# A change to a kernel

A Trainium2 kernel in raw Bass. Each change is traced through the code before it is run; then its result is given, and at the end why.

## The inputs

From the reference program:

~~~python
D_MODEL = 1024
BATCH = 1
SEQ = 512
DEPTH = 1
CHUNK = 64
HEAD_DIM = 64
D_MIX = D_MODEL
N_MIXERS = 4
D_GROUP = D_MIX // N_MIXERS
POOL_WINDOWS = (2, 4, 8, 16)
POOL_GROUPS = len(POOL_WINDOWS)
POOL_CH = D_GROUP // POOL_GROUPS
B_HEADS = D_GROUP // HEAD_DIM
B_LEFT_CHUNKS = 8
B_BAND = (B_LEFT_CHUNKS + 1) * CHUNK
REL_CLIP = 128
C_HEADS = D_GROUP // HEAD_DIM
C_KV_HEADS = 2
C_GRP = C_HEADS // C_KV_HEADS
C_WINDOW = 128
C_WIN_CHUNKS = C_WINDOW // CHUNK
C_BAND = C_WIN_CHUNKS * CHUNK
SGU_GROUPS = 4
SGU_CH = D_GROUP // SGU_GROUPS
SGU_LEN = 128
IN_WIDTHS = (D_GROUP,
             D_GROUP, D_GROUP, D_GROUP,
             C_HEADS * HEAD_DIM, C_KV_HEADS * HEAD_DIM, C_KV_HEADS * HEAD_DIM,
             D_GROUP, D_GROUP)
D_IN = sum(IN_WIDTHS)
IN_SPLITS = [int(s) for s in np.cumsum(IN_WIDTHS)[:-1]]
PEER_HEADS = 8
N_KEYS = 128
N_EXPERTS = N_KEYS * N_KEYS
PEER_TOPK = 16
D_QUERY = 256
D_SUBKEY = D_QUERY // 2
PEER_BLOCK = 128
LN_EPS = 1e-5
NEG = -1e30
def setup_inputs(seed: int = 0) -> dict:
    key = jax.random.key(seed)
    ks = jax.random.split(key, 24)
    nrm = lambda k, shape, s: jax.random.normal(k, shape, jnp.float32) * s
    L = DEPTH
    return {
        "x": nrm(ks[0], (BATCH, SEQ, D_MODEL), 1.0),
        "ln_in_g": 1.0 + nrm(ks[1], (D_MODEL,), 0.02),
        "ln_in_b": nrm(ks[2], (D_MODEL,), 0.02),
        "w_in": nrm(ks[3], (L, D_MODEL, D_IN), D_MODEL ** -0.5),
        "w_out": nrm(ks[4], (L, D_MIX, D_MODEL), D_MIX ** -0.5 * BETA),
        "pool_lin": nrm(ks[5], (L, POOL_GROUPS, POOL_CH, POOL_CH), POOL_CH ** -0.5),
        "pool_scale": 1.0 + nrm(ks[6], (L, D_GROUP), 0.1),
        "rel_bias": nrm(ks[7], (L, B_HEADS, 2 * REL_CLIP + 1), 0.3),
        "sinks": nrm(ks[8], (L, C_HEADS), 0.5),
        "sgu_ln_g": 1.0 + nrm(ks[9], (L, D_GROUP), 0.02),
        "sgu_ln_b": nrm(ks[10], (L, D_GROUP), 0.02),
        "sgu_w": nrm(ks[11], (L, SGU_GROUPS, SGU_LEN, SGU_LEN), SGU_LEN ** -0.5),
        "sgu_b": 1.0 + nrm(ks[12], (L, SGU_GROUPS, SGU_LEN), 0.01),
        "ln1_g": 1.0 + nrm(ks[13], (L, D_MODEL), 0.02),
        "ln1_b": nrm(ks[14], (L, D_MODEL), 0.02),
        "peer_wq": nrm(ks[15], (L, D_MODEL, PEER_HEADS * D_QUERY), D_MODEL ** -0.5),
        "peer_keys": nrm(ks[16], (L, PEER_HEADS, 2, N_KEYS, D_SUBKEY), D_SUBKEY ** -0.5),
        "expert_u": nrm(ks[17], (L, N_EXPERTS, D_MODEL), D_MODEL ** -0.5),
        "expert_v": nrm(ks[18], (L, N_EXPERTS, D_MODEL), BETA),
        "ln2_g": 1.0 + nrm(ks[19], (L, D_MODEL), 0.02),
        "ln2_b": nrm(ks[20], (L, D_MODEL), 0.02),
    }
def setup_inputs(seed=0):
    import zlib
    import numpy as np
    out = dict(_drawn_inputs(seed))
    spreads = {}
    factors = {'sinks': 19.925,
     'sgu_ln_g': 16.424,
     'sgu_ln_b': 10.895,
     'sgu_b': 15.246,
     'ln2_g': 22.858,
     'ln2_b': 23.714,
     'rel_bias': 2.915}
    for name, (base, spread) in spreads.items():
        noise = np.random.default_rng([zlib.crc32(name.encode()), seed]).standard_normal(out[name].shape)
        drawn = base * np.exp(spread * noise) if base else spread * noise
        out[name] = __import__('jax').numpy.asarray(drawn.astype(out[name].dtype))
    for name, factor in factors.items():
        out[name] = (out[name] * factor).astype(out[name].dtype)
    return out
~~~

## The kernel

This version passes the check below. Parts that the changes do not touch are left out, as marked.

~~~python
from contextlib import ExitStack
import numpy as np
import concourse.bass as bass
from concourse import mybir
F32 = mybir.dt.float32
F32R = mybir.dt.float32r
BF16 = mybir.dt.bfloat16
U32 = mybir.dt.uint32
ALU = mybir.AluOpType
ACT = mybir.ActivationFunctionType
AX = mybir.AxisListType
P = 128
T = 512
D = 1024
TB = T // P
DC = D // P
GROUP = 256
DH = 64
HEADS = 4
CHUNK = 64
POOL_WINDOWS = (2, 4, 8, 16)
REL_CLIP = 128
ALPHA = 2.0 ** 0.25
EPS = 1e-5
NEG = -1e30
SCALE = DH ** -0.5
LOWEST = -3.0e38
PH = 8
TOPK = 16
NKEYS = 128
NHZ = 2 * PH
NSEL = PH * TOPK
TOKENS = 16
QUARTERS = TOKENS // 4
WSTEPS = P // TOKENS
TILES = NKEYS
UNROLL = 4
STEPS = TILES // UNROLL
GROUP_JOBS = 2 * TB
AHEAD = TILES // 2
BEFORE_W = (4, 10, 10, 8)
AHEAD_AT = tuple(sum(BEFORE_W[:b + 1]) + WSTEPS * b for b in range(TB))
SLOTS_BANK = 4
PIECES = 8
CH_CHUNKS = 9
A0, BQ0, BK0, CQ0, CK0 = 0, 2, 4, 6, 8
TOK0 = CH_CHUNKS * P
BV0, CV0, DU0, DV0 = 0, 256, 384, 640
TOKW = 896
C_HEAD_AT = (0, 2, 1, 3)
BANKS = 6
WQ_SLOTS = 3
def attention_tiles():
    tiles = []
    for h in range(HEADS):
        for qb in range(TB):
            tiles.append(("b", h, qb, list(range(qb + 1))))
            tiles.append(("c", h, qb, list(range(max(0, qb - 1), qb + 1))))
    return tiles
ATT = attention_tiles()
NATT = len(ATT)
SCORE_ORDER = [("x1T", 0), ("x1T", 1), ("sc", 0), ("x1T", 2), ("sc", 1), ("x1T", 3), ("sc", 2), ("sc", 3)]
def psum_jobs():
    jobs = []
    for tb in range(TB):
        jobs += [(("xT", tb, half), "act") for half in range(2)]
    for c in range(CH_CHUNKS):
        jobs.append((("hT", c), "act" if c % 2 else "dve"))
        if c == 3:
            jobs += [(("bias", i), "dve") for i in range(2)]
    for tb in range(TB):
        jobs += [(("vals", tb), "dve"), (("gates", tb), "act")]
    for n in range(NATT + 2):
        if n < NATT:
            jobs.append((("S", n), "dve"))
        if 1 <= n <= NATT:
            jobs.append((("PT", n - 1), "act"))
        if n >= 2:
            jobs.append((("PV", n - 2), "dve"))
        if n < NATT:
            jobs.append((("M", n // 2, n % 2), "act" if n % 2 else "dve"))
    jobs += [(("pool", c), "act") for c in range(2)]
    jobs += [(("sgu", tb), "dve") for tb in range(TB)]
    jobs += [(("mixT", c), "act") for c in range(6)]
    for tb in range(TB):
        jobs += [(("out", tb, half), "dve") for half in range(2)]
    for what, tb in SCORE_ORDER:
        jobs += [((what, tb, g), "act") for g in range(2 if what == "x1T" else 4)]
    return jobs
JOBS = psum_jobs()
assert sum(BEFORE_W) + WSTEPS * TB == AHEAD
assert UNROLL == 4 and BEFORE_W[0] == 4 and all(n % 2 == 0 for n in BEFORE_W)
JOB_AT = {name: n for n, (name, _) in enumerate(JOBS)}
def need(eng, semaphore, value):
    if not isinstance(value, int) or value > 0:
        eng.wait_ge(semaphore, value)
def evacuations(upto):
    return {e: sum(1 for _, x in JOBS[:upto] if x == e) for e in ("act", "dve")}
def hybrid_layer(nc, x, w_in, w_out, pool_lin, pool_scale, rel_ext, sinks, sgu_ln_g, sgu_ln_b, sgu_wT,
                 sgu_bT, ln_in_g, ln_in_b, ln1_g, ln1_b, ln2_g, ln2_b, wq_keys, expert_uT, expert_v,
                 identity_c, flip_c, alibi_c, inv_count_c, iota_c, w_dram, g_dram, out):
    with ExitStack() as ctx:
        def sb(name, shape, dt=F32):
            return ctx.enter_context(nc.sbuf_tensor(name, shape, dt))
        def sem(name):
            return ctx.enter_context(nc.semaphore(name))
# ... lines 107 to 113 left out
        row = sb("row", [P, 8, 4])
        small = sb("small", [P, 16])
        pool_scale_sb = sb("pool_scale_sb", [P, 2])
        sink_sb = sb("sink_sb", [P, HEADS])
        sgu_b_sb = sb("sgu_b_sb", [P, HEADS])
        with ExitStack() as low:
            arena_w = low.enter_context(nc.sbuf_tensor("arena_w", [P, DC * 2048], F32))
            w_in_sb = arena_w[:, :].rearrange("p (c n) -> p c n", c=DC)
            score_w = w_in_sb
            with ExitStack() as front:
                def fb(name, shape, dt=F32):
                    return front.enter_context(nc.sbuf_tensor(name, shape, dt))
                w_out_sb = fb("w_out_sb", [P, DC, D])
                mix_tok = fb("mix_tok", [P, TB, 2 * GROUP])
                ln_vectors = fb("ln_vectors", [P, 4, D])
                lnv = [ln_vectors[:, i, :] for i in range(4)]
                alibi = fb("alibi", [P, HEADS, 256])
                xT = fb("xT", [P, DC, T])
                hT = fb("hT", [P, CH_CHUNKS, T])
                ht = fb("ht", [P, TB, TOKW])
                bias_b = fb("bias_b", [P, HEADS, 256])
                s_sb = fb("s_sb", [P, 2, T])
                pT_sb = fb("pT_sb", [P, 2, T])
                pool_lin_sb = fb("pool_lin_sb", [P, 2, DH])
                inv_count = fb("inv_count", [P, 2, 16])
            mixT = xT
            wq_ring = xT[:, :, :].rearrange("p c t -> p (c t)")[:, 0:WQ_SLOTS * (D + NKEYS)]\
                .rearrange("p (s n) -> p s n", s=WQ_SLOTS)
            flip = pT_sb[:, 0, 0:P]
            sgu_w_sb = lnv[0][:, 0:HEADS * P].rearrange("p (g t) -> p g t", g=HEADS)
            lnv_sgu = lnv[0][:, 512:1024].rearrange("p (i n) -> p i n", i=2)
            with ExitStack() as route:
                def rb(name, shape, dt=F32):
                    return route.enter_context(nc.sbuf_tensor(name, shape, dt))
                rb("x_halves", [P, 2, DC, T])
                wbuf = rb("wbuf", [P, TILES, P])
                cand = rb("cand", [P, PH * TOPK * TOPK])
                topv_t = rb("topv_t", [P, NHZ * TOPK])
                topi_t = rb("topi_t", [P, NHZ * TOPK], U32)
                topi_ft = rb("topi_ft", [P, NHZ * TOPK])
                work_t = rb("work_t", [P, 4 * NKEYS])
                best_t = rb("best_t", [P, NSEL])
                pos_t = rb("pos_t", [P, 3, NSEL], U32)
                slots = rb("slots", [P, 3, NSEL])
                slotT = rb("slotT", [P, 3, P])
                l_ring = rb("l_ring", [P, TOKENS, P])
            wbuf_flat = wbuf[:, :, :].rearrange("p i t -> p (i t)")
            x1T = [wbuf_flat[:, i * D:(i + 1) * D].rearrange("p (c t) -> p c t", c=DC) for i in range(2)]
            score_sb = [wbuf_flat[:, 8192 + tb * 2048:8192 + (tb + 1) * 2048] for tb in range(TB)]
            topv, topi, topi_f, work = topv_t[:, :], topi_t[:, :], topi_ft[:, :], work_t[:, :]
            r_ring = cand[:, :].rearrange("p (t i) -> p t i", t=TOKENS)
            hot = cand[:, 0:PH * TOPK * TOPK]
            best = best_t[:, :]
            pos, pos_a, pos_b = (pos_t[:, i, :] for i in range(3))
            with ExitStack() as dense:
                def db(name, shape, dt=F32):
                    return dense.enter_context(nc.sbuf_tensor(name, shape, dt))
                x_hi = db("x_hi", [P, DC, T], F32R)
                x_lo = db("x_lo", [P, DC, T], F32R)
                db("wbuf_place", [P, TILES, P])
                a_hi = db("a_hi", [P, UNROLL, T], F32R)
# ... lines 175 to 178 left out
            with ExitStack() as last:
                ln2_vectors = last.enter_context(nc.sbuf_tensor("ln2_vectors", [P, 2, D], F32))
        with ExitStack() as low:
            def eb(name, shape, dt=F32):
                return low.enter_context(nc.sbuf_tensor(name, shape, dt))
            u_raw = eb("u_raw", [P, 2, DC, P])
            u_hi = eb("u_hi", [P, 2, DC, P], F32R)
            u_lo = eb("u_lo", [P, 2, DC, P], F32R)
            with ExitStack() as ahead:
                late_scores = ahead.enter_context(nc.sbuf_tensor("late_scores", [P, 2, 2048], F32))
                ahead.enter_context(nc.sbuf_tensor("v_hi_rest", [P, 4096], F32))
                g_stage = ahead.enter_context(nc.sbuf_tensor("g_stage", [P, 2, T], F32))
            v_raw = eb("v_raw", [P, 2, D])
            v_hi = eb("v_hi", [P, UNROLL, D], F32R)
            v_lo = eb("v_lo", [P, UNROLL, D], F32R)
        psum = ctx.enter_context(nc.psum_tensor("psum", [P, 8, 512], F32))
        x_loaded = [sem(f"x_loaded{t}") for t in range(TB)]
        w_in_loaded = [sem(f"w_in_loaded{c}") for c in range(4)]
        ln_in_loaded = sem("ln_in_loaded")
        ident_loaded = sem("ident_loaded")
        tables_loaded = sem("tables_loaded")
        bias_loaded = sem("bias_loaded")
        sgu_w_loaded = sem("sgu_w_loaded")
        w_out_loaded = sem("w_out_loaded")
        wq_loaded = [sem(f"wq_loaded{s}") for s in range(WQ_SLOTS)]
        ln2_loaded = sem("ln2_loaded")
        pe_job = sem("pe_job")
# ... lines 206 to 248 left out
        evac_sem = {"act": act_evac, "dve": dve_evac}
        def bank(name):
            return psum[:, JOB_AT[name] % BANKS, :]
        def produced(eng, name):
            eng.wait_ge(pe_job, JOB_AT[name] + 1)
        def evacuated(eng, name):
            n = JOB_AT[name]
            e = JOBS[n][1]
            eng.wait_ge(evac_sem[e], evacuations(n + 1)[e])
        def tile_of(c, k):
            return c * 2 + (AHEAD + k if k < 2 else k - 2)
        LN_IN, LN_SGU, LN_1, LN_2 = 0, 4, 8, 12
        N_TABLES = 9
        block = ctx.enter_context(nc.Block())
        @block.sync
        def _(sp):
            def bcast(dst, src, done):
                n = src.shape[0]
                sp.dma_start(dst, src.rearrange("(a n) -> a n", a=1).to_broadcast([P, n])).then_inc(done, 16)
            sp.dma_start(ident[:, :], identity_c).then_inc(ident_loaded, 16)
            for tb in range(TB):
                sp.dma_start(x_sb[:, tb, :], x[tb * P:(tb + 1) * P, :]).then_inc(x_loaded[tb], 16)
                if tb == 0:
                    bcast(lnv[0], ln_in_g, ln_in_loaded)
                    bcast(lnv[1], ln_in_b, ln_in_loaded)
            for i in range(4):
                cols = slice(i * 512, (i + 1) * 512)
                sp.dma_start(w_in_sb[:, :, cols], w_in[:, cols].rearrange("(c p) n -> p c n", p=P))\
                    .then_inc(w_in_loaded[i], 16)
                if i == 1:
                    sp.dma_start(flip, flip_c).then_inc(bias_loaded, 16)
                    for h in range(HEADS):
                        src = bass.AP(tensor=rel_ext.tensor, offset=h * 512 + 1, ap=[[1, P], [1, 256]])
                        sp.dma_start(s_sb[:, h // 2, (h % 2) * 256:(h % 2) * 256 + 256], src)\
                            .then_inc(bias_loaded, 16)
            sp.dma_start(alibi[:, :, :], alibi_c).then_inc(tables_loaded, 16)
            sp.dma_start(pool_lin_sb[:, :, :], pool_lin).then_inc(tables_loaded, 16)
            sp.dma_start(pool_scale_sb[:, :], pool_scale).then_inc(tables_loaded, 16)
            sp.dma_start(inv_count[:, :, :], inv_count_c).then_inc(tables_loaded, 16)
            sp.dma_start(iota[:, :], iota_c).then_inc(tables_loaded, 16)
            bcast(sink_sb[:, :], sinks, tables_loaded)
            sp.dma_start(sgu_b_sb[:, :], sgu_bT).then_inc(tables_loaded, 16)
            bcast(lnv[2], ln1_g, tables_loaded)
            bcast(lnv[3], ln1_b, tables_loaded)
            sp.dma_start(w_out_sb[:, :, :], w_out.rearrange("(c p) n -> p c n", p=P)).then_inc(w_out_loaded, 16)
            sp.wait_ge(ln_done, LN_IN + TB)
            sp.dma_start(sgu_w_sb, sgu_wT).then_inc(sgu_w_loaded, 16)
            bcast(lnv_sgu[:, 0, :], sgu_ln_g, sgu_w_loaded)
            bcast(lnv_sgu[:, 1, :], sgu_ln_b, sgu_w_loaded)
            w_rows = w_dram.rearrange("i j t -> (i j) t")
            g_rows = g_dram.rearrange("i j t -> (i j) t")
            def load_u(h, s):
                n = h * 2 + s
                need(sp, u_lo_done, n - 1)
                sp.dma_start(u_raw[:, s, :, :].rearrange("p c e -> p (c e)"),
                             expert_uT[bass.ds(n * P, P), :]).then_inc(u_raw_loaded[s], 16)
            def store_g(h, s):
                n = h * 2 + s
                sp.wait_ge(gelu_done, n + 1)
                sp.dma_start(g_rows[bass.ds(n * P, P), :], g_stage[:, s, :]).then_inc(g_stored[s], 16)
            def load_v(c, k):
                need(sp, v_lo_done, c * UNROLL + k - 1)
                sp.dma_start(v_raw[:, k % 2, :], expert_v[bass.ds(tile_of(c, k) * P, P), :])\
                    .then_inc(v_raw_loaded[k % 2], 16)
            def load_w(c, k):
                need(sp, a_done, (c - 1) * UNROLL + k + 1)
                sp.dma_start(w_tile[:, k, :], w_rows[bass.ds(tile_of(c, k) * P, P), :])\
                    .then_inc(w_tile_loaded[k], 16)
                if k >= 2:
                    sp.dma_start(g_tile[:, k - 2, :], g_rows[bass.ds(tile_of(c, k) * P, P), :])\
                        .then_inc(g_tile_loaded[k - 2], 16)
            produced(sp, ("gates", TB - 1))
            for m in range(NHZ):
                if m >= WQ_SLOTS:
                    produced(sp, ("M", m - WQ_SLOTS, 1))
                sp.dma_start(wq_ring[:, m % WQ_SLOTS, :], wq_keys[m]).then_inc(wq_loaded[m % WQ_SLOTS], 16)
            evacuated(sp, ("sc", TB - 1, 3))
            for s in range(2):
                load_u(0, s)
            sp.dma_start(late_scores[:, :, :].rearrange("p b n -> p (b n)"), wbuf_flat[:, 12288:16384])\
                .then_inc(scores_moved, 16)
            def ahead_pair(h):
                for s in range(2):
                    load_u(h + 1, s)
                    store_g(h, s)
            w_view = w_dram.rearrange("i j t -> j i t")
            for tb in range(TB):
                h0 = (AHEAD_AT[tb] - BEFORE_W[tb]) // 2
                pairs = 0
                if tb:
                    pairs = PIECES // 2
                    sp.wait_ge(w_evac, 2 + QUARTERS * WSTEPS * tb)
                    with sp.Fori(0, pairs) as i:
                        for s in range(2):
                            tiles = bass.ds((i * 2 + s) * (TILES // PIECES), TILES // PIECES)
# ... lines 344 to 356 left out
            def load_step(c, last=False):
                for k in range(UNROLL):
                    if not isinstance(c, int) or c or k >= 2:
                        load_v(c, k)
                    load_w(c, k)
                    if k < 2 and not last:
                        load_u(c + AHEAD // 2 + 1, k)
# ... lines 364 to 375 left out
        def _(pe):
            opened = [0]
            def open_job(name):
                n = JOB_AT[name]
                assert n == opened[0]
                opened[0] += 1
                if n >= BANKS:
                    evacuated(pe, JOBS[n - BANKS][0])
                return bank(name)
            def close(ins):
                ins.then_inc(pe_job, 1)
            pe.wait_ge(ident_loaded, 16)
            for tb in range(TB):
                pe.wait_ge(ln_done, LN_IN + tb + 1)
                for half in range(2):
                    ps = open_job(("xT", tb, half))
                    for j in range(4):
                        c = 4 * half + j
                        last = nc.tensor.transpose(ps[:, j * P:(j + 1) * P], x_sb[:, tb, c * P:(c + 1) * P],
                                                   ident[:, :])
                    close(last)
            evacuated(pe, ("xT", TB - 1, 1))
            for m in range(CH_CHUNKS):
                ps = open_job(("hT", m))
                if m % 4 == 0:
                    pe.wait_ge(w_in_loaded[m // 4], 16)
                for c in range(DC):
                    last = nc.tensor.matmul(ps[:, :], w_in_sb[:, c, m * P:(m + 1) * P], xT[:, c, :],
                                            start=(c == 0), stop=(c == DC - 1))
                close(last)
                if m == 3:
                    pe.wait_ge(bias_loaded, 16 * (HEADS + 1))
                    for i in range(2):
                        close(nc.tensor.matmul(open_job(("bias", i)), flip, s_sb[:, i, :],
                                               start=True, stop=True))
            pe.wait_ge(w_in_loaded[3], 16)
            for tb in range(TB):
                for name, col, width in (("vals", 0, 384), ("gates", 384, 512)):
                    ps = open_job((name, tb))
                    for c in range(DC):
                        last = nc.tensor.matmul(ps[:, 0:width], xT[:, c, tb * P:(tb + 1) * P],
                                                w_in_sb[:, c, TOK0 + col:TOK0 + col + width],
                                                start=(c == 0), stop=(c == DC - 1))
                    close(last)
            def scores(n):
                kind, h, qb, kbs = ATT[n]
                ps = open_job(("S", n))
                at = h if kind == "b" else C_HEAD_AT[h]
                lo = DH * (at % 2)
                qc = (BQ0 if kind == "b" else CQ0) + at // 2
                kc = BK0 + h // 2 if kind == "b" else CK0
                evacuated(pe, ("hT", qc))
                evacuated(pe, ("hT", kc))
                close(nc.tensor.matmul(ps[:, 0:P * len(kbs)], hT[lo:lo + DH, qc, qb * P:(qb + 1) * P],
                                       hT[lo:lo + DH, kc, kbs[0] * P:(kbs[-1] + 1) * P],
                                       start=True, stop=True))
            def transposes(n):
                ps = open_job(("PT", n))
                pe.wait_ge(exp_done, n + 1)
                for j in range(len(ATT[n][3])):
                    last = nc.tensor.transpose(ps[:, j * P:(j + 1) * P], s_sb[:, n % 2, j * P:(j + 1) * P],
                                               ident[:, :])
                close(last)
            def values(n):
                kind, h, qb, kbs = ATT[n]
                ps = open_job(("PV", n))
                col = BV0 + DH * h if kind == "b" else CV0 + DH * (h // 2)
                evacuated(pe, ("vals", kbs[-1]))
                evacuated(pe, ("PT", n))
                for j, kb in enumerate(kbs):
                    last = nc.tensor.matmul(ps[:, 0:DH], pT_sb[:, n % 2, j * P:(j + 1) * P],
                                            ht[:, kb, col:col + DH], start=(j == 0), stop=(j == len(kbs) - 1))
                close(last)
            def fold(m, g):
                ps = open_job(("M", m, g))
                pe.wait_ge(wq_loaded[m % WQ_SLOTS], 16 * (m // WQ_SLOTS + 1))
                for j in range(4):
                    c = 4 * g + j
                    last = nc.tensor.matmul(ps[:, j * P:(j + 1) * P], wq_ring[:, m % WQ_SLOTS, c * P:(c + 1) * P],
                                            wq_ring[:, m % WQ_SLOTS, D:D + NKEYS], start=True, stop=True)
                close(last)
# ... lines 457 to 521 left out
            def transpose_slots(tb):
                pe.wait_ge(slots_ready, tb + 1)
                need(pe, slots_evac, tb)
                for i in range(3):
                    last = nc.tensor.transpose(psum[:, SLOTS_BANK, i * P:(i + 1) * P], slots[:, i, :], ident[:, :])
                last.then_inc(slots_transposed, 1)
            def hidden_part(h, s, part):
                if part == 0:
                    n = h * 2 + s
                    need(pe, gelu_done, n - 1)
                    pe.wait_ge(u_hi_done, n + 1)
                    pe.wait_ge(u_lo_done, n + 1)
                for d in (2 * part, 2 * part + 1):
                    for w, x, i in ((u_hi, x_hi, 0), (u_hi, x_lo, 1), (u_lo, x_hi, 2)):
                        last = nc.tensor.matmul(psum[:, s, :], w[:, s, d, :], x[:, d, :],
                                                start=(d == 0 and i == 0), stop=(d == DC - 1 and i == 2))
                if part == 3:
                    last.then_inc(h_done, 1)
            def hidden(h, s):
                for part in range(4):
                    hidden_part(h, s, part)
# ... lines 543 to 587 left out
            def step(c, first=False):
                for k in range(2):
                    hidden(c + AHEAD // 2, k)
                    if not first:
                        add_up(c - 1, 1, k)
                add_up(c, 0, 0)
                add_up(c, 0, 1)
            step(0, first=True)
            with pe.Fori(1, STEPS) as c:
                step(c)
            add_up(STEPS - 1, 1, 0)
            add_up(STEPS - 1, 1, 1)
        @block.scalar
        def _(act):
            def evac(name, out_ap, in_ap, func=ACT.Copy, **kw):
                produced(act, name)
                nc.scalar.activation(out_ap, in_ap, func, **kw).then_inc(act_evac, 1)
            def ln_std(n):
                act.wait_ge(var_ready, n + 1)
                nc.scalar.activation(std[:, 0:1], mean_var[:, 1:2], ACT.Sqrt, bias=eps[:, :]).then_inc(std_ready, 1)
            act.wait_ge(eps_set, 1)
            for tb in range(TB):
                ln_std(LN_IN + tb)
            for tb in range(TB):
                for half in range(2):
                    evac(("xT", tb, half), xT[:, 4 * half:4 * half + 4, tb * P:(tb + 1) * P],
                         bank(("xT", tb, half)).rearrange("p (j t) -> p j t", j=4))
            for m in range(1, CH_CHUNKS, 2):
                evac(("hT", m), hT[:, m, :], bank(("hT", m)))
            for tb in range(TB):
                evac(("gates", tb), ht[:, tb, DU0:TOKW], bank(("gates", tb)), ACT.Gelu)
                ln_std(LN_SGU + tb)
            for n in range(NATT + 1):
                if n < NATT:
                    kind, h, qb, kbs = ATT[n]
                    act.wait_ge(max_ready, n + 1)
# ... lines 624 to 629 left out
                if n >= 1:
                    m = n - 1
                    if m >= 2:
                        produced(act, ("PV", m - 2))
                    w = P * len(ATT[m][3])
                    evac(("PT", m), pT_sb[:, m % 2, 0:w], bank(("PT", m))[:, 0:w])
                if n < NATT and n % 2:
                    name = ("M", n // 2, 1)
# ... lines 638 to 647 left out
            def u_high(h, s):
                act.wait_ge(u_raw_loaded[s], (h + 1) * 16)
                need(act, h_done, h * 2 + s - 1)
                nc.scalar.activation(u_hi[:, s, :, :], u_raw[:, s, :, :], ACT.Copy).then_inc(u_hi_done, 1)
            def after_h(h, s):
                act.wait_ge(h_done, h * 2 + (s + 1))
                need(act, g_stored[s], h * 16)
                nc.scalar.activation(g_stage[:, s, :], psum[:, s, :], ACT.Gelu).then_inc(gelu_done, 1)
                u_high(h + 1, s)
# ... lines 657 to 662 left out
                    def evacuate(s, q):
                        act.wait_ge(w_product, (g * 2 + (s + b * WSTEPS)) * QUARTERS + (q + 1 + QUARTERS))
                        act.sem_inc(w_turn, 1)
                        nc.scalar.activation(
                            wbuf[:, :, bass.ds(g * (2 * TOKENS) + (s * TOKENS + 4 * q), 4)]
                            .rearrange("p i t -> p t i"),
                            psum[:, BANKS + q % 2, :].rearrange("p (t i) -> p t i", t=4), ACT.Copy)\
                            .then_inc(w_evac, 1)
# ... lines 671 to 674 left out
            def gates_exp(tb):
                act.wait_ge(gate_in, tb + 1)
                nc.scalar.activation(slots[:, 2, :], slots[:, 2, :], ACT.Exp).then_inc(gate_exp, 1)
# ... lines 678 to 730 left out
            def v_high(c, k):
                act.wait_ge(v_raw_loaded[k % 2], (c * 2 + (k // 2 + 1)) * 16)
                need(act, y_done, ((c - 1) * 2 + (k // 2 + 1)) * GROUP_JOBS)
                nc.scalar.activation(v_hi[:, k, :], v_raw[:, k % 2, :], ACT.Copy).then_inc(v_hi_done, 1)
            def a_high(c, k):
                act.wait_ge(a_done, c * UNROLL + (k + 1))
                need(act, y_done, ((c - 1) * 2 + (k // 2 + 1)) * GROUP_JOBS)
                nc.scalar.activation(a_hi[:, k, :], a_full[:, k % 2, :], ACT.Copy).then_inc(a_hi_done, 1)
            step(0)
            with act.Fori(1, STEPS - 1) as c:
# ... lines 741 to 745 left out
        def _(dve):
            steps = [0]
            def link(ins):
                steps[0] += 1
                ins.then_inc(dve_chain, 1)
                dve.wait_ge(dve_chain, steps[0])
            def evac_done(ins):
                ins.then_inc(dve_evac, 1)
            def layer_norm(n, src, width, gain, bias):
                pieces = max(1, width // 512)
                w = width // pieces
                for i in range(pieces):
                    last = nc.vector.bn_stats(stats[:, i, :], src[:, i * w:(i + 1) * w])
                link(last)
                nc.vector.bn_aggr(mean_var[:, :], stats[:, 0:pieces, :].rearrange("p a b -> p (a b)"))\
                    .then_inc(var_ready, 1)
                dve.wait_ge(var_ready, n + 1)
                nc.vector.scalar_tensor_tensor(out=src, in0=src, scalar=mean_var[:, 0:1], in1=gain,
                                               op0=ALU.subtract, op1=ALU.mult)
                dve.wait_ge(std_ready, n + 1)
                link(nc.vector.reciprocal(std[:, 1:2], std[:, 0:1]))
                nc.vector.scalar_tensor_tensor(out=src, in0=src, scalar=std[:, 1:2], in1=bias,
                                               op0=ALU.mult, op1=ALU.add).then_inc(ln_done, 1)
            dve.wait_ge(ln_in_loaded, 32)
            for tb in range(TB):
                dve.wait_ge(x_loaded[tb], 16)
                layer_norm(LN_IN + tb, x_sb[:, tb, :], D, lnv[0], lnv[1])
            def pool_means():
                evacuated(dve, ("hT", A0 + 1))
                for c in range(2):
                    a = hT[:, A0 + c, :]
                    src = a
                    for k in range(4 if c else 2):
                        shift = 1 << k
                        lo = DH if k == (3 if c else 1) else 0
                        dst = s_sb[:, k % 2, :]
                        if lo and k:
                            nc.vector.tensor_copy(dst[0:lo, :], src[0:lo, :])
                        nc.vector.tensor_copy(dst[lo:P, 0:shift], src[lo:P, 0:shift])
                        link(nc.vector.tensor_tensor(dst[lo:P, shift:T], src[lo:P, shift:T],
                                                     src[lo:P, 0:T - shift], ALU.add))
                        src = dst
                    link(nc.vector.tensor_tensor(small[:, 0:16], src[:, 0:16], inv_count[:, c, :], ALU.mult))
                    link(nc.vector.tensor_tensor(small[:, 0:16], small[:, 0:16], a[:, 0:16], ALU.subtract))
                    for g in range(2):
                        lo = DH * g
                        w = POOL_WINDOWS[2 * c + g]
                        last = nc.vector.scalar_tensor_tensor(out=a[lo:lo + DH, 16:T], in0=src[lo:lo + DH, 16:T],
                                                              scalar=1.0 / w, in1=a[lo:lo + DH, 16:T],
                                                              op0=ALU.mult, op1=ALU.subtract)
                    link(last)
                    nc.vector.tensor_copy(a[:, 0:16], small[:, 0:16]).then_inc(pooled, 1)
                    dve.wait_ge(pooled, c + 1)
            for m in range(0, CH_CHUNKS, 2):
                produced(dve, ("hT", m))
                evac_done(nc.vector.tensor_copy(hT[:, m, :], bank(("hT", m))))
                if m == 2:
                    for i in range(2):
                        produced(dve, ("bias", i))
                        evac_done(nc.vector.tensor_copy(bias_b[:, 2 * i:2 * i + 2, :],
                                                        bank(("bias", i)).rearrange("p (h n) -> p h n", h=2)))
            dve.wait_ge(tables_loaded, 16 * N_TABLES)
            dve.wait_ge(sgu_w_loaded, 48)
            for tb in range(TB):
                produced(dve, ("vals", tb))
                evac_done(nc.vector.tensor_copy(ht[:, tb, 0:384], bank(("vals", tb))[:, 0:384]))
                if tb == 0:
                    pool_means()
                evacuated(dve, ("gates", tb))
                layer_norm(LN_SGU + tb, ht[:, tb, DV0:DV0 + GROUP], GROUP, lnv_sgu[:, 0, :], lnv_sgu[:, 1, :])
            dve.wait_ge(masks_set, 2)
            cs = 0
            for n in range(NATT + 2):
                if n < NATT:
                    kind, h, qb, kbs = ATT[n]
                    ps = bank(("S", n))
                    produced(dve, ("S", n))
                    if n >= 2:
                        produced(dve, ("PT", n - 2))
                    s = s_sb[:, n % 2, :]
                    r = row[:, n % 8, :]
                    near = min(2, len(kbs))
                    far = P * (len(kbs) - near)
                    bias = bias_b if kind == "b" else alibi
                    if far:
                        nc.vector.tensor_scalar(s[:, 0:far], ps[:, 0:far], SCALE, bias_b[:, h, 0:1],
                                                ALU.mult, ALU.add)
                    last = nc.vector.scalar_tensor_tensor(
                        out=s[:, far:far + P * near], in0=ps[:, far:far + P * near], scalar=SCALE,
                        in1=bias[:, h, 256 - P * near:256], op0=ALU.mult, op1=ALU.add)
                    evac_done(last)
# ... lines 837 to 965 left out
            def make_a(c, k):
# ... lines 967 to 979 left out
                nc.vector.tensor_tensor(a_lo[:, k, :], a_full[:, k % 2, :], a_hi[:, k, :].bitcast(F32),
                                        ALU.subtract).then_inc(a_lo_done, 1)
            def add_y(c, pair, jobs):
                for i in jobs:
                    job = (c * 2 + pair) * GROUP_JOBS + i
                    tb, half = divmod(i, 2)
                    y = x_sb[:, tb, half * 512:(half + 1) * 512]
                    need(dve, y_evac, job - GROUP_JOBS + 1)
                    dve.wait_ge(y_done, job + 1)
                    nc.vector.tensor_tensor(y, y, psum[:, 4 + i % 4, :], ALU.add).then_inc(y_evac, 1)
            def step(c, first=False):
                halves = (range(4), range(4, 8))
                for k in range(2):
                    make_a(c, k)
                    if not first:
                        add_y(c - 1, 1, halves[k])
                for k in range(2):
                    make_a(c, 2 + k)
                    add_y(c, 0, halves[k])
            step(0, first=True)
            with dve.Fori(1, STEPS) as c:
                step(c)
            dve.wait_ge(ln2_loaded, 32)
            for tb in range(TB):
                add_y(STEPS - 1, 1, (2 * tb, 2 * tb + 1))
                dve.wait_ge(y_evac, 2 * STEPS * GROUP_JOBS - 2 * (TB - 1 - tb))
                layer_norm(LN_2 + tb, x_sb[:, tb, :], D, ln2_vectors[:, 0, :], ln2_vectors[:, 1, :])
        @block.gpsimd
        def _(pool):
            nc.gpsimd.memset(eps[:, :], EPS).then_inc(eps_set, 1)
            pool.wait_ge(sgu_w_loaded, 48)
            nc.gpsimd.affine_select(out=sgu_w_sb, in_=sgu_w_sb, compare_op=ALU.is_ge, fill=0.0,
                                    base=0, pattern=[[0, HEADS], [1, P]], channel_multiplier=-1)\
                .then_inc(masks_set, 1)
            evacuated(pool, ("bias", 1))
            nc.gpsimd.memset(bias_b[0:CHUNK, :, 256 - CHUNK:256], NEG).then_inc(masks_set, 1)
            def low_x(tb):
                for half in range(2):
                    chunks = slice(4 * half, 4 * half + 4)
                    evacuated(pool, ("x1T", tb, half))
                    pool.wait_ge(x_hi_done, 2 * tb + half + 1)
                    last = nc.gpsimd.tensor_tensor(x_lo[:, chunks, tb * P:(tb + 1) * P], x1T[tb % 2][:, chunks, :],
                                                   x_hi[:, chunks, tb * P:(tb + 1) * P].bitcast(F32),
                                                   ALU.subtract)
                last.then_inc(x_lo_done, 1)
            def u_low(h, s):
                pool.wait_ge(u_hi_done, h * 2 + (s + 1))
                nc.gpsimd.tensor_tensor(u_lo[:, s, :, :], u_raw[:, s, :, :], u_hi[:, s, :, :].bitcast(F32),
                                        ALU.subtract).then_inc(u_lo_done, 1)
            for what, tb in SCORE_ORDER:
                if what == "x1T":
                    low_x(tb)
            u_low(0, 0)
            with pool.Fori(0, AHEAD // 2) as h:
                u_low(h, 1)
                u_low(h + 1, 0)
            u_low(AHEAD // 2, 1)
            def v_low(c, k):
                pool.wait_ge(v_hi_done, c * UNROLL + (k + 1))
                nc.gpsimd.tensor_tensor(v_lo[:, k, :], v_raw[:, k % 2, :], v_hi[:, k, :].bitcast(F32),
                                        ALU.subtract).then_inc(v_lo_done, 1)
            def step(c, last=False):
                for k in range(UNROLL):
                    if k == 2 and not last:
                        for s in range(2):
                            u_low(c + (AHEAD // 2 + 1), s)
                    v_low(c, k)
            for s in range(2):
                pool.wait_ge(g_stored[s], 16 * (AHEAD // 2))
            with pool.Fori(0, STEPS - 1) as c:
                step(c)
            step(STEPS - 1, last=True)
def shape_constants():
# ... lines 1053 to 1059 left out
    alibi = np.where(seen[:, None, :], -slopes[None, :, None] * dist[:, None, :], NEG).astype(np.float32)
# ... lines 1061 to 1063 left out
    iota = np.tile(np.arange(P, dtype=np.float32), (P, 1))
    return np.eye(P, dtype=np.float32), alibi, inv, iota
def kernel(**inputs):
# ... lines 1067 to 1069 left out
    w_in = a["w_in"][0]
# ... lines 1071 to 1074 left out
    ident, alibi, inv, iota = shape_constants()
# ... lines 1076 to 1098 left out
    args = [nc.dram_tensor(k, v.shape, mybir.dt.from_np(v.dtype), kind="ExternalInput").ap()
            for k, v in arrays.items()]
    out = nc.dram_tensor("out", (T, D), F32, kind="ExternalOutput").ap()
    w_dram = nc.dram_tensor("w_scratch", (TILES, P, T - P), F32).ap()
    g_dram = nc.dram_tensor("g_scratch", (AHEAD, P, T), F32).ap()
# ... lines 1104 to 1107 left out
~~~

## The check

Each version is built for the chip and then run in the instruction-level simulator with its race detector on. The run must end, and the outputs must be finite and agree with the reference within bounds. A version can fail by a data race, a semaphore race, a deadlock, NaN or inf, wrong values, a read of memory that it has not written, or a refusal by the build. The simulator fills memory that was never written with NaN and refuses most reads of bytes that still belong to an earlier tile.

## Change 1, to the kernel above

~~~diff
--- before.py
+++ after.py
@@ -63,7 +63,7 @@
 def psum_jobs():
     jobs = []
     for tb in range(TB):
-        jobs += [(("xT", tb, half), "act") for half in range(2)]
+        jobs += [(("xT", tb, half), "dve") for half in range(2)]
     for c in range(CH_CHUNKS):
         jobs.append((("hT", c), "act" if c % 2 else "dve"))
         if c == 3:
@@ -117,18 +117,23 @@
         sink_sb = sb("sink_sb", [P, HEADS])
         sgu_b_sb = sb("sgu_b_sb", [P, HEADS])
         with ExitStack() as low:
-            arena_w = low.enter_context(nc.sbuf_tensor("arena_w", [P, DC * 2048], F32))
-            w_in_sb = arena_w[:, :].rearrange("p (c n) -> p c n", c=DC)
-            score_w = w_in_sb
+            with ExitStack() as project:
+                w_in_hi, w_in_lo = (project.enter_context(nc.sbuf_tensor(name, [P, 2, DC, 512], F32R))
+                                    for name in ("w_in_hi", "w_in_lo"))
+            score_w = low.enter_context(nc.sbuf_tensor("score_w", [P, DC, 2048], F32))
             with ExitStack() as front:
                 def fb(name, shape, dt=F32):
                     return front.enter_context(nc.sbuf_tensor(name, shape, dt))
                 w_out_sb = fb("w_out_sb", [P, DC, D])
+                with ExitStack() as project:
+                    x_in_hi, x_in_lo = (project.enter_context(nc.sbuf_tensor(name, [P, DC, T], F32R))
+                                        for name in ("x_in_hi", "x_in_lo"))
                 mix_tok = fb("mix_tok", [P, TB, 2 * GROUP])
+                mixT = fb("mixT", [P, DC, T])
+                alibi = fb("alibi", [P, HEADS, 256])
+                fb("rest_of_x_in_lo", [P, 1024])
                 ln_vectors = fb("ln_vectors", [P, 4, D])
                 lnv = [ln_vectors[:, i, :] for i in range(4)]
-                alibi = fb("alibi", [P, HEADS, 256])
-                xT = fb("xT", [P, DC, T])
                 hT = fb("hT", [P, CH_CHUNKS, T])
                 ht = fb("ht", [P, TB, TOKW])
                 bias_b = fb("bias_b", [P, HEADS, 256])
@@ -136,8 +141,8 @@
                 pT_sb = fb("pT_sb", [P, 2, T])
                 pool_lin_sb = fb("pool_lin_sb", [P, 2, DH])
                 inv_count = fb("inv_count", [P, 2, 16])
-            mixT = xT
-            wq_ring = xT[:, :, :].rearrange("p c t -> p (c t)")[:, 0:WQ_SLOTS * (D + NKEYS)]\
+            w_in_raw = w_out_sb[:, :, :].rearrange("p c n -> p (c n)").rearrange("p (s c n) -> p s c n", s=2, c=DC)
+            wq_ring = mixT[:, :, :].rearrange("p c t -> p (c t)")[:, 0:WQ_SLOTS * (D + NKEYS)]\
                 .rearrange("p (s n) -> p s n", s=WQ_SLOTS)
             flip = pT_sb[:, 0, 0:P]
             sgu_w_sb = lnv[0][:, 0:HEADS * P].rearrange("p (g t) -> p g t", g=HEADS)
@@ -159,7 +164,7 @@
                 l_ring = rb("l_ring", [P, TOKENS, P])
             wbuf_flat = wbuf[:, :, :].rearrange("p i t -> p (i t)")
             x1T = [wbuf_flat[:, i * D:(i + 1) * D].rearrange("p (c t) -> p c t", c=DC) for i in range(2)]
-            score_sb = [wbuf_flat[:, 8192 + tb * 2048:8192 + (tb + 1) * 2048] for tb in range(TB)]
+            score_sb = [wbuf_flat[:, (tb + 1) * 2048:(tb + 2) * 2048] for tb in range(TB)]
             topv, topi, topi_f, work = topv_t[:, :], topi_t[:, :], topi_ft[:, :], work_t[:, :]
             r_ring = cand[:, :].rearrange("p (t i) -> p t i", t=TOKENS)
             hot = cand[:, 0:PH * TOPK * TOPK]
@@ -193,6 +198,10 @@
             v_lo = eb("v_lo", [P, UNROLL, D], F32R)
         psum = ctx.enter_context(nc.psum_tensor("psum", [P, 8, 512], F32))
         x_loaded = [sem(f"x_loaded{t}") for t in range(TB)]
+        alibi_loaded = sem("alibi_loaded")
+        x_in_hi_done = sem("x_in_hi_done")
+        w_in_hi_done = sem("w_in_hi_done")
+        w_in_lo_done = sem("w_in_lo_done")
         w_in_loaded = [sem(f"w_in_loaded{c}") for c in range(4)]
         ln_in_loaded = sem("ln_in_loaded")
         ident_loaded = sem("ident_loaded")
@@ -258,7 +267,7 @@
         def tile_of(c, k):
             return c * 2 + (AHEAD + k if k < 2 else k - 2)
         LN_IN, LN_SGU, LN_1, LN_2 = 0, 4, 8, 12
-        N_TABLES = 9
+        N_TABLES = 8
         block = ctx.enter_context(nc.Block())
         @block.sync
         def _(sp):
@@ -273,7 +282,8 @@
                     bcast(lnv[1], ln_in_b, ln_in_loaded)
             for i in range(4):
                 cols = slice(i * 512, (i + 1) * 512)
-                sp.dma_start(w_in_sb[:, :, cols], w_in[:, cols].rearrange("(c p) n -> p c n", p=P))\
+                need(sp, w_in_lo_done, 4 * (i - 1))
+                sp.dma_start(w_in_raw[:, i % 2, :, :], w_in[:, cols].rearrange("(c p) n -> p c n", p=P))\
                     .then_inc(w_in_loaded[i], 16)
                 if i == 1:
                     sp.dma_start(flip, flip_c).then_inc(bias_loaded, 16)
@@ -281,7 +291,6 @@
                         src = bass.AP(tensor=rel_ext.tensor, offset=h * 512 + 1, ap=[[1, P], [1, 256]])
                         sp.dma_start(s_sb[:, h // 2, (h % 2) * 256:(h % 2) * 256 + 256], src)\
                             .then_inc(bias_loaded, 16)
-            sp.dma_start(alibi[:, :, :], alibi_c).then_inc(tables_loaded, 16)
             sp.dma_start(pool_lin_sb[:, :, :], pool_lin).then_inc(tables_loaded, 16)
             sp.dma_start(pool_scale_sb[:, :], pool_scale).then_inc(tables_loaded, 16)
             sp.dma_start(inv_count[:, :, :], inv_count_c).then_inc(tables_loaded, 16)
@@ -290,6 +299,7 @@
             sp.dma_start(sgu_b_sb[:, :], sgu_bT).then_inc(tables_loaded, 16)
             bcast(lnv[2], ln1_g, tables_loaded)
             bcast(lnv[3], ln1_b, tables_loaded)
+            sp.wait_ge(w_in_lo_done, DC * 2)
             sp.dma_start(w_out_sb[:, :, :], w_out.rearrange("(c p) n -> p c n", p=P)).then_inc(w_out_loaded, 16)
             sp.wait_ge(ln_done, LN_IN + TB)
             sp.dma_start(sgu_w_sb, sgu_wT).then_inc(sgu_w_loaded, 16)
@@ -318,6 +328,7 @@
                     sp.dma_start(g_tile[:, k - 2, :], g_rows[bass.ds(tile_of(c, k) * P, P), :])\
                         .then_inc(g_tile_loaded[k - 2], 16)
             produced(sp, ("gates", TB - 1))
+            sp.dma_start(alibi[:, :, :], alibi_c).then_inc(alibi_loaded, 16)
             for m in range(NHZ):
                 if m >= WQ_SLOTS:
                     produced(sp, ("M", m - WQ_SLOTS, 1))
@@ -325,7 +336,7 @@
             evacuated(sp, ("sc", TB - 1, 3))
             for s in range(2):
                 load_u(0, s)
-            sp.dma_start(late_scores[:, :, :].rearrange("p b n -> p (b n)"), wbuf_flat[:, 12288:16384])\
+            sp.dma_start(late_scores[:, :, :].rearrange("p b n -> p (b n)"), wbuf_flat[:, 3 * 2048:5 * 2048])\
                 .then_inc(scores_moved, 16)
             def ahead_pair(h):
                 for s in range(2):
@@ -395,27 +406,30 @@
                                                    ident[:, :])
                     close(last)
             evacuated(pe, ("xT", TB - 1, 1))
+            passes = ((w_in_hi, x_in_hi), (w_in_hi, x_in_lo), (w_in_lo, x_in_hi))
             for m in range(CH_CHUNKS):
                 ps = open_job(("hT", m))
-                if m % 4 == 0:
-                    pe.wait_ge(w_in_loaded[m // 4], 16)
+                pe.wait_ge(w_in_lo_done, m + 1)
+                piece, col = divmod(m * P, 512)
                 for c in range(DC):
-                    last = nc.tensor.matmul(ps[:, :], w_in_sb[:, c, m * P:(m + 1) * P], xT[:, c, :],
-                                            start=(c == 0), stop=(c == DC - 1))
+                    for i, (w, x) in enumerate(passes):
+                        last = nc.tensor.matmul(ps[:, :], w[:, piece % 2, c, col:col + P], x[:, c, :],
+                                                start=(c == 0 and i == 0), stop=(c == DC - 1 and i == 2))
                 close(last)
                 if m == 3:
                     pe.wait_ge(bias_loaded, 16 * (HEADS + 1))
                     for i in range(2):
                         close(nc.tensor.matmul(open_job(("bias", i)), flip, s_sb[:, i, :],
                                                start=True, stop=True))
-            pe.wait_ge(w_in_loaded[3], 16)
-            for tb in range(TB):
-                for name, col, width in (("vals", 0, 384), ("gates", 384, 512)):
+            for tb in range(TB):
+                for name, piece, col, width in (("vals", 2, P, 384), ("gates", 3, 0, 512)):
                     ps = open_job((name, tb))
+                    pe.wait_ge(w_in_lo_done, 4 * (piece + 1))
                     for c in range(DC):
-                        last = nc.tensor.matmul(ps[:, 0:width], xT[:, c, tb * P:(tb + 1) * P],
-                                                w_in_sb[:, c, TOK0 + col:TOK0 + col + width],
-                                                start=(c == 0), stop=(c == DC - 1))
+                        for i, (w, x) in enumerate(passes):
+                            last = nc.tensor.matmul(ps[:, 0:width], x[:, c, tb * P:(tb + 1) * P],
+                                                    w[:, piece % 2, c, col:col + width],
+                                                    start=(c == 0 and i == 0), stop=(c == DC - 1 and i == 2))
                     close(last)
             def scores(n):
                 kind, h, qb, kbs = ATT[n]
@@ -606,14 +620,31 @@
                 act.wait_ge(var_ready, n + 1)
                 nc.scalar.activation(std[:, 0:1], mean_var[:, 1:2], ACT.Sqrt, bias=eps[:, :]).then_inc(std_ready, 1)
             act.wait_ge(eps_set, 1)
-            for tb in range(TB):
-                ln_std(LN_IN + tb)
-            for tb in range(TB):
+            ln_std(LN_IN)
+            def high_w_in(m):
+                piece, col = divmod(m * P, 512)
+                act.wait_ge(w_in_loaded[piece], 16)
+                if piece >= 2 and col == 0:
+                    produced(act, ("hT", 4 * (piece - 1) - 1))
+                nc.scalar.activation(w_in_hi[:, piece % 2, :, col:col + P],
+                                     w_in_raw[:, piece % 2, :, col:col + P], ACT.Copy).then_inc(w_in_hi_done, 1)
+            for tb in range(TB):
+                if tb + 1 < TB:
+                    ln_std(LN_IN + tb + 1)
                 for half in range(2):
-                    evac(("xT", tb, half), xT[:, 4 * half:4 * half + 4, tb * P:(tb + 1) * P],
-                         bank(("xT", tb, half)).rearrange("p (j t) -> p j t", j=4))
+                    produced(act, ("xT", tb, half))
+                    nc.scalar.activation(x_in_hi[:, 4 * half:4 * half + 4, tb * P:(tb + 1) * P],
+                                         bank(("xT", tb, half)).rearrange("p (j t) -> p j t", j=4), ACT.Copy)\
+                        .then_inc(x_in_hi_done, 1)
+                if tb >= 2:
+                    high_w_in(tb - 2)
+            high_w_in(2)
             for m in range(1, CH_CHUNKS, 2):
+                for k in (m + 2, m + 3):
+                    high_w_in(k)
                 evac(("hT", m), hT[:, m, :], bank(("hT", m)))
+            for m in range(CH_CHUNKS + 2, 2 * DC):
+                high_w_in(m)
             for tb in range(TB):
                 evac(("gates", tb), ht[:, tb, DU0:TOKW], bank(("gates", tb)), ACT.Gelu)
                 ln_std(LN_SGU + tb)
@@ -766,10 +797,21 @@
                 link(nc.vector.reciprocal(std[:, 1:2], std[:, 0:1]))
                 nc.vector.scalar_tensor_tensor(out=src, in0=src, scalar=std[:, 1:2], in1=bias,
                                                op0=ALU.mult, op1=ALU.add).then_inc(ln_done, 1)
+            def low_x_in(tb):
+                for half in range(2):
+                    dve.wait_ge(x_in_hi_done, 2 * tb + half + 1)
+                    chunks = slice(4 * half, 4 * half + 4)
+                    high = x_in_hi[:, chunks, tb * P:(tb + 1) * P].bitcast(F32)
+                    evac_done(nc.vector.tensor_tensor(
+                        x_in_lo[:, chunks, tb * P:(tb + 1) * P],
+                        bank(("xT", tb, half)).rearrange("p (j t) -> p j t", j=4), high, ALU.subtract))
             dve.wait_ge(ln_in_loaded, 32)
             for tb in range(TB):
                 dve.wait_ge(x_loaded[tb], 16)
                 layer_norm(LN_IN + tb, x_sb[:, tb, :], D, lnv[0], lnv[1])
+                if tb:
+                    low_x_in(tb - 1)
+            low_x_in(TB - 1)
             def pool_means():
                 evacuated(dve, ("hT", A0 + 1))
                 for c in range(2):
@@ -813,6 +855,7 @@
                     pool_means()
                 evacuated(dve, ("gates", tb))
                 layer_norm(LN_SGU + tb, ht[:, tb, DV0:DV0 + GROUP], GROUP, lnv_sgu[:, 0, :], lnv_sgu[:, 1, :])
+            dve.wait_ge(alibi_loaded, 16)
             dve.wait_ge(masks_set, 2)
             cs = 0
             for n in range(NATT + 2):
@@ -1007,6 +1050,13 @@
         @block.gpsimd
         def _(pool):
             nc.gpsimd.memset(eps[:, :], EPS).then_inc(eps_set, 1)
+            for m in range(2 * DC):
+                piece, col = divmod(m * P, 512)
+                pool.wait_ge(w_in_hi_done, m + 1)
+                nc.gpsimd.tensor_tensor(w_in_lo[:, piece % 2, :, col:col + P],
+                                        w_in_raw[:, piece % 2, :, col:col + P],
+                                        w_in_hi[:, piece % 2, :, col:col + P].bitcast(F32), ALU.subtract)\
+                    .then_inc(w_in_lo_done, 1)
             pool.wait_ge(sgu_w_loaded, 48)
             nc.gpsimd.affine_select(out=sgu_w_sb, in_=sgu_w_sb, compare_op=ALU.is_ge, fill=0.0,
                                     base=0, pattern=[[0, HEADS], [1, P]], channel_multiplier=-1)\
~~~

### Trace

1. The diff, in order.
- `psum_jobs`: the eight `xT` jobs go from "act" to "dve".
- Layout: `w_in_hi`, `w_in_lo` share bytes with `score_w`; `x_in_hi`, `x_in_lo` share bytes with `mix_tok`, `mixT`, `alibi`, `rest_of_x_in_lo`; `w_in_raw` views `w_out_sb`; `wq_ring` views `mixT`.
- `score_sb[tb]` starts at `(tb + 1) * 2048`; the late copy reads 6144:10240.
- New semaphores `alibi_loaded`, `x_in_hi_done`, `w_in_hi_done`, `w_in_lo_done`; `N_TABLES` becomes 8.
- SP: four gated loads into two raw slots, a later `w_out` load, a later `alibi` load.
- PE: three F32R passes for hT, vals, gates.
- ACT: rounded x and w, with `ln_std` interleaved.
- DVE: `low_x_in`, and a wait on `alibi_loaded`.
- Pool: sixteen subtractions into `w_in_lo`.

2. Space. Per partition: score_w 65536, w_out 32768, the x region 8192+16384+4096+4096 = 32768, ln_vectors 16384, hT 18432, ht 14336, bias_b, s_sb and pT_sb 4096 each, pool_lin 512, inv_count 128. The sum is 193152. The visible permanent small tensors are 232 bytes. The declarations at lines 107 to 113 are left out; x_sb by its use is 16384, ident and iota 512 each, and the statistics tensors are small. That gives about 210900 against about 208 KiB usable, by the Trainium skill's page on SBUF. The front stack grows by 4096 bytes and about 2 KiB remains above it; the hidden lines cannot be confirmed in full. Both projection tensors are 2*8*512*4 = 32768 bytes, so the pair fills exactly score_w. The x pair is 2*16384, exactly the four later tensors.

3. Do the moved score slots hit live data? With offsets from the start of `low` in KiB: wbuf is 96–160, x1T 96–104, score_sb 104–136. The front has mix_tok 96–104, mixT 104–120, alibi 120–124, rest 124–128, lnv[0] 128–132, lnv[1] 132–136, lnv[2..3] 136–144. The scores stop at 136, just before the ln1 vectors. mixT is read by the `out` jobs, which all precede x1T and sc in JOBS; an ACT evacuation waits on `produced`, and matmuls complete in program order. The sgu weights and alibi are read by earlier jobs or by evacuations on which PE waited. Scores for blocks 2 and 3 lie at 6144:10240, which is what the DMA now copies. Closed.

4. The LN and xT phase by hand. ACT runs `ln_std(0)`, `ln_std(1)`, then the two x_in_hi copies for block 0. DVE runs LN0, LN1, `low_x_in(0)`, LN2, `low_x_in(1)`, LN3, then blocks 2 and 3. DVE waits for x_in_hi_done 2 only after LN1 has posted var_ready 2, which ACT needs first. PE needs ln_done 1 for job 0, and job 6 needs job 0 evacuated, which DVE does before LN2. At the middle trip, ACT's `ln_std(2)` precedes the copies for block 1; DVE reaches LN2 after low_x_in(0), whose copies are already behind ACT. No cycle.

5. Can ACT and DVE read one PSUM bank together, which the Trainium skill's page on PSUM calls a collision? DVE waits `x_in_hi_done, 2 * tb + half + 1`, so ACT's read of that bank has completed. ACT then moves to another bank. The bank reopens on dve_evac, after both reads. The subtraction has one PSUM input and one SBUF input, which is legal for VectorE.

6. Counts of evacuation. `low_x_in` adds eight `evac_done` before hT 0, in JOBS order; ACT no longer increments act_evac for xT. `evacuated(pe, ("xT", TB - 1, 1))` becomes dve_evac 8, which also implies x_in_hi_done 8. Nothing in the count drifts.

7. The w pipeline. SP loads pieces 0 and 1 with no wait (values -4 and 0), piece 2 after w_in_lo_done 4, piece 3 after 8. ACT issues high 0, 1, 2, then 3, 4, hT1; 5, 6, hT3; 7, 8, hT5; 9, 10, hT7; 11 to 15. High 8 waits `w_in_loaded[2]` and hT 3; high 12 waits `w_in_loaded[3]` and hT 7.
Does high 8 overwrite `w_in_hi` while Pool still reads it? Piece 2 arrives only after w_in_lo_done 4, so Pool has finished columns 0 to 3. PE's reads of slot 0 end with hT 3. For `w_in_lo`, Pool's m = 8 waits w_in_hi_done 9, which follows the same waits. Piece 3 repeats it with 8 and hT 7. Raw slots are refilled only after Pool's subtraction, itself after ACT's copy.

8. Is there a cycle through the banks? hT 4 is job 14 and needs hT 0 from DVE. hT 5 needs hT 1 from ACT, preceded by high 3 and 4, which wait on loads only. hT 7 needs hT 3, preceded by 5 and 6. hT 8 needs w_in_lo_done 9, from high 8, before hT 5's evacuation; that needs hT 3 alone. vals 0 needs 12 and gates 0 needs 16; high 15 needs hT 7 only. DVE holds vals for sgu_w_loaded, which SP issues after w_in_lo_done 16 and `w_out`; neither needs vals. Pool's subtractions precede its sgu wait, and eps precedes them. Closed.

9. Columns. hT 8 is piece 2, column 0. vals begin at 1152 = 2*512 + 128, width 384; gates at 1536 = 3*512. By then slot 0 holds piece 2 and slot 1 piece 3. Start is on c = 0, i = 0 and stop on c = 7, i = 2; one group per bank. The dropped low-by-low term is small, as in `hidden_part`. The loop names w and x become local to PE's function; the printed uses there are within their own loops.

10. Reuse after projection. SP waits for gates of block 3 before alibi and wq_ring. DVE waits `alibi_loaded` before using it. mix_tok, and score_w as the target of M, are written after later PE jobs; the latter's hidden evacuation goes behind `produced` where printed. `w_out` waits w_in_lo_done 16. The tables are pool_lin, pool_scale, inv_count, iota, sinks, sgu_b and two ln1 vectors: eight.

11. New operands: Pool touches SBUF only, and F32R destinations written by ACT, DVE and Pool have counterparts in u_hi, a_lo and u_lo. Each x and w byte is written before PE's first read under those waits.

12. Forecast: no fault follows from the printed lines. The riskiest new access is the reuse of the `w_in_hi` slots, closed by `need(sp, w_in_lo_done, 4 * (i - 1))` together with `produced(act, ("hT", 4 * (piece - 1) - 1))`. The remaining doubt is hidden lines and the close space total. The version should pass.

Verdict before the run: it passes the check (chance of passing: 88 in 100).

### Result

The version passed the check.

## Why change 1 passed

A near version deadlocked:

~~~text
DeadlockException: Deadlock detected!
simulate(): machine quiescent with 57 timeline(s) still parked — deadlock:
  core 0 I-3736: parked on SemWait { wait: SyncWait { sync_type: semaphore, id: 128, ant_name: Some("var_ready"), wait_mode: sem_ge_imm, wait_value: Some(3), wait_reg: None }, receive_overhead_ns: 8 }
  core 0 I-5099: parked on SemWait { wait: SyncWait { sync_type: semaphore, id: 105, ant_name: Some("x_in_hi_done"), wait_mode: sem_ge_imm, wait_value: Some(1), wait_reg: None }, receive_overhead_ns: 7 }
[cut]
~~~

From that version to this one:

~~~diff
--- before.py
+++ after.py
@@ -621,6 +621,5 @@
                 nc.scalar.activation(std[:, 0:1], mean_var[:, 1:2], ACT.Sqrt, bias=eps[:, :]).then_inc(std_ready, 1)
             act.wait_ge(eps_set, 1)
-            for tb in range(TB):
-                ln_std(LN_IN + tb)
+            ln_std(LN_IN)
             def high_w_in(m):
                 piece, col = divmod(m * P, 512)
@@ -631,4 +630,6 @@
                                      w_in_raw[:, piece % 2, :, col:col + P], ACT.Copy).then_inc(w_in_hi_done, 1)
             for tb in range(TB):
+                if tb + 1 < TB:
+                    ln_std(LN_IN + tb + 1)
                 for half in range(2):
                     produced(act, ("xT", tb, half))
~~~

The easiest place to break is the order of work on ACT and DVE in the input normalisation. DVE now runs `low_x_in(tb - 1)` between two layer norms, so each engine waits for the other inside one loop.

In the passing version ACT runs `ln_std(LN_IN)`, then at tb = 0 `ln_std(LN_IN + tb + 1)`, then the two `x_in_hi` copies for block 0. From DVE these need `var_ready` 2 and, through PE's transposes, `ln_done` 1; DVE posts both by its second norm, before `low_x_in(0)`. At tb = 1 ACT asks for `var_ready` 3; its block 0 copies are already issued, so DVE passes `x_in_hi_done` and reaches the third norm.

The near version ran all four `ln_std` calls before any copy. Its message shows I-3736 parked on `var_ready` 3 and I-5099 on `x_in_hi_done` 1. The message names no engine, but by the code these are ACT in `ln_std(2)` and DVE in `low_x_in(0)`: in the printed code only `low_x_in` waits on `x_in_hi_done`, and DVE, parked there, has not reached its own wait for `var_ready` 3. DVE posts `var_ready` 3 only after `low_x_in(0)`, and ACT copies only after `ln_std(3)`: a cycle. The deciding rule comes from the code: each engine's program meets its waits in order, so a wait must not stand ahead of the increment that the other engine needs to satisfy it.

The trace in hindsight. The forecast was right. Step 4 decided it: it traced `ln_std(0)`, `ln_std(1)`, the block 0 copies, then `ln_std(2)`, which is the order the near version broke. Step 12 ranked the `w_in_hi` slot reuse as riskiest; the near version's run instead shows the danger in step 4's place.



The pass settles for the build and simulator the doubt in step 2, where left-out declarations kept the space total from being confirmed. Steps 3 and 10 leaned on partly hidden evacuations, and step 11 on the hidden declaration of `a_lo`; the run passes with them. The bank hand-over in step 5 is closed by `x_in_hi_done` in the code; a chip run is not run.

To carry over. When a change puts a consumer step between two rounds of a loop that two engines share, write both engines' wait and increment order for the first three rounds and check that neither runs its waits for later rounds ahead of the increment the other needs now.
